# Transformer layer: pooling and state-space mixer, convolutional feed-forward, prompt plus samples

A Trainium2 kernel in Tile, and a series of changes to it. Each change is traced through the code, then its result is given.

The kernel runs one layer over 256 prompt and 32 sample tokens, with features on the 128 partitions and all 288 tokens on the free axis. Weights arrive through four rotating `raw` slots and are split by the scalar and vector engines into a high and a low part, and most products are three matmuls accumulated in a PSUM tile, mainly of tag `acc` (five slots), with helpers in tag `aux` (three slots). A first loop over the nine entries of `FIRST` transposes the input, starts the first projection and computes the token norms. The mixer follows, then the residual sum in `x1`, then the up and down projections. Tile derives the semaphores from tile accesses, and `pin` keeps chosen instructions in program order on their engine.

## The inputs

The reference program's inputs, by name, type and shape:

~~~text
x_prompt: float32 [1, 256, 2048]
x_sample: float32 [1, 32, 2048]
cache_pool: float32 [1, 1, 15, 1024]
state_ssd_conv: float32 [1, 1, 3, 2560]
state_ssd: float32 [1, 1, 32, 64, 128]
state_ffn_conv: float32 [1, 1, 2, 11264]
norm_mix_pre: float32 [1, 2048]
w_in: float32 [1, 2048, 5664]
w_pool: float32 [1, 4, 256, 256]
pool_scale: float32 [1, 1024]
ssd_conv_w: float32 [1, 4, 2560]
ssd_conv_b: float32 [1, 2560]
ssd_dt_bias: float32 [1, 32]
ssd_a_log: float32 [1, 32]
ssd_d: float32 [1, 32]
ssd_norm: float32 [1, 2048]
w_out: float32 [1, 3072, 2048]
norm_mix_post: float32 [1, 2048]
norm_ffn_pre: float32 [1, 2048]
w_up: float32 [1, 2048, 11264]
ffn_conv_w: float32 [1, 3, 11264]
ffn_conv_b: float32 [1, 11264]
w_down: float32 [1, 5632, 2048]
norm_ffn_post: float32 [1, 2048]
~~~

## The kernel

This version passes the check below. Parts that the changes do not touch are left out, as marked.

~~~python
from contextlib import ExitStack
import concourse.bass as bass
import concourse.tile as tile
from concourse import mybir
from concourse._compat import with_exitstack
from concourse.masks import make_identity
F32 = mybir.dt.float32
F32R = mybir.dt.float32r
AF = mybir.ActivationFunctionType
ALU = mybir.AluOpType
AX = mybir.AxisListType
PSUM = bass.MemoryType.PSUM
DRAM = bass.MemoryType.DRAM
P = 128
TC = {"schedule_with_timeline_sim": True}
D_MODEL = 2048
NP_ = 256
NS = 32
NT = NP_ + NS
D_POOL = 1024
D_SSD = 2048
CONV = 2560
HEADS = 32
D_FF = 5632
EPS = 1e-6
KD = D_MODEL // P
NX = D_SSD // P
NF = D_FF // P
NXC = CONV // P
NU = D_POOL // P
BLK = ((0, P), (P, P), (NP_, NS))
WINDOWS = (2, 4, 8, 16)
HALF = NF // 2
MW = 416
EVAC = 100
SUMS_AFTER = 2
XS_RATE = (0, 0, 1, 0, 1, 0, 1, 0)
Z_RATE = (1, 0, 1, 1, 0, 1, 1, 0)
TAIL = NT - P
NB = 512
FIRST = ((0, 1), (1, 1), (2, 2), (4, 2), (6, 2), (8, 2), (10, 2), (12, 2), (14, 2))
BUSY = 17
PARAMETERS = 5
SQUARES = 4
@with_exitstack
def body(
    ctx: ExitStack,
    tc: tile.TileContext,
    x_prompt,
# ... lines 50 to 82 left out
):
    nc = tc.nc
    act, dve, pool, pe, sp = nc.scalar, nc.vector, nc.gpsimd, nc.tensor, nc.sync
    def rows(ap):
        return ap.rearrange("o (t p) -> (o t) p", p=P)
    def rows3(ap):
        return ap.rearrange("o r (t p) -> (o r t) p", p=P)
    def rows4(ap):
        return ap.rearrange("o b r (t p) -> (o b r t) p", p=P)
    const = ctx.enter_context(tc.tile_pool(name="const", bufs=1))
    wpool = ctx.enter_context(tc.tile_pool(name="wpool", bufs=4))
    apool = ctx.enter_context(tc.tile_pool(name="apool", bufs=16))
    bpool = ctx.enter_context(tc.tile_pool(name="bpool", bufs=20))
    acc_ps = ctx.enter_context(tc.tile_pool(name="acc_ps", bufs=5, space=PSUM))
    aux_ps = ctx.enter_context(tc.tile_pool(name="aux_ps", bufs=3, space=PSUM))
    dram = ctx.enter_context(tc.tile_pool(name="dram", bufs=1, space=DRAM))
    def aux(shape, name):
        return aux_ps.tile(shape, F32, tag="aux", name=name)
    def atile(name):
        return apool.tile([P, 2, NT], F32R, tag="a", name=name)
    def btile(name):
        return bpool.tile([P, NT], F32, tag="b", name=name)
    def split_from(a, src, scale=None):
        if scale is None:
            act.activation(a[:, 0, :], src, AF.Copy)
            dve.tensor_tensor(a[:, 1, :], src, a[:, 0, :].bitcast(F32), op=ALU.subtract)
        else:
            return (
                act.activation(a[:, 0, :], src, AF.Copy, scale=scale),
                dve.scalar_tensor_tensor(
                    a[:, 1, :], src, scale, a[:, 0, :].bitcast(F32), op0=ALU.mult, op1=ALU.subtract
                ),
            )
    ahead = [0]
    pin = tc.keep_in_program_order
    def fetch_w(view, kb, nk, c0, nc_):
        raw = wpool.tile([P, nk, nc_], F32, tag="raw", name="raw")
        with tc.high_priority(offset=ahead[0]):
            if len(view.shape) == 4:
                for c in range(kb // 4, (kb + nk) // 4):
                    k = 4 * c - kb
                    sp.dma_start(out=raw[:, k : k + 4, :], in_=view[:, c, :, c0 : c0 + nc_])
            else:
                sp.dma_start(out=raw, in_=view[:, kb : kb + nk, c0 : c0 + nc_])
        return raw
    def split_w(raw, kb, nk, nc_, after=(), pin=None):
        out = []
        step = min(nk, 1024 // nc_)
        for k in range(0, nk, step):
            n = min(step, nk - k)
            hi = wpool.tile([P, n, nc_], F32R, tag="hi", name="whi")
            lo = wpool.tile([P, n, nc_], F32R, tag="lo", name="wlo")
            with ExitStack() as order:
                order.enter_context(tc.high_priority(offset=ahead[0]))
                for ins in after:
                    order.enter_context(tc.issue_after(ins.ins))
                ins = (
                    act.activation(hi, raw[:, k : k + n, :], AF.Copy),
                    dve.tensor_tensor(lo, raw[:, k : k + n, :], hi.bitcast(F32), op=ALU.subtract),
                )
                if pin:
                    for x in ins:
                        pin(x)
            out.append([(kb + k + i, hi[:, i, :], lo[:, i, :]) for i in range(n)])
        return out
    def split_narrow(raw, kb, nk, nc_):
        both = xin.tile([P, nk, 2, nc_], F32R, tag="both", bufs=4, name="both")
        pin(act.activation(both[:, :, 0, :], raw, AF.Copy))
        pin(dve.tensor_tensor(both[:, :, 1, :], raw, both[:, :, 0, :].bitcast(F32), op=ALU.subtract))
        return [(kb + k, both[:, k, :, :].rearrange("p r c -> p (r c)")) for k in range(nk)]
    def mm3(out, wh, wl, a, start, stop, then=lambda ins: ins):
        then(pe.matmul(out, wh, a[:, 0, :], start=start, stop=False))
        then(pe.matmul(out, wh, a[:, 1, :], start=False, stop=False))
        then(pe.matmul(out, wl, a[:, 0, :], start=False, stop=stop))
    def project(view, groups, acts, ksplit, before=None, done=None, spare=(), hold=(), behind=None):
        n_all = sum(-(-w // P) for _, w in groups)
        accs = [acc_ps.tile([P, NT], F32, tag="acc", name="acc") for m in range(n_all - len(spare))]
        accs.extend(spare)
        k_first, k_last = ksplit[0][0], ksplit[-1][0] + ksplit[-1][1] - 1
        after = before(*ksplit[0]) if before else None
        for i, (kb, n) in enumerate(ksplit):
            raws = [fetch_w(view, kb, n, c0, w) for c0, w in groups]
            nxt = None
            if before and i + 1 < len(ksplit):
                nxt = before(*ksplit[i + 1])
            m0 = 0
            for raw, (c0, w) in zip(raws, groups):
                parts = split_w(raw, kb, n, w, ((after or ()) if m0 else ()) + (hold if i else ()))
                for q, part in enumerate(parts):
                    for m in range(w // P):
                        c = slice(m * P, (m + 1) * P)
                        with ExitStack() as order:
                            if behind and part[-1][0] == k_last and m0 + m > SUMS_AFTER:
                                order.enter_context(tc.issue_after(behind[-1].ins))
                            for k, hi, lo in part:
                                mm3(accs[m0 + m], hi[:, c], lo[:, c], acts[k], k == k_first, k == k_last)
                        if done and i + 1 == len(ksplit) and q + 1 == len(parts):
                            done(m0 + m, accs[m0 + m])
                m0 += w // P
            after = nxt
        return accs
    def blocks_out(d, t, src, pool_):
        s = pool_.tile([P, NT], F32, tag="blocks", bufs=1, name="blocks")
        dve.transpose(s, src)
        dv = d[:, t * P : (t + 1) * P].rearrange("(j r) (i f) -> i r j f", r=32, f=32)
        for i in range(4):
            sp.dma_start(out=dv[i], in_=s[32 * i : 32 * (i + 1), :].rearrange("r (j f) -> r j f", f=32))
    K16 = [(0, 8), (8, 8)]
    ones = const.tile([P, P], F32, name="ones")
    pool.memset(ones, 1.0)
    start = ExitStack()
    xin = start.enter_context(tc.tile_pool(name="xin", bufs=1))
    busy = xin.tile([P, NT], F32R, name="busy")
    for o, n in BLK:
        pin(dve.tensor_copy(busy[:, o : o + n], ones[:, 0:n]))
    ident = const.tile([P, P], F32, name="ident")
    make_identity(nc, ident)
    xt = xin.tile([P, 9, 4, P], F32, name="xt")
    xpv = x_prompt.rearrange("o (b t) (c i w) -> i t (o b) c w", t=NS, i=4, w=P)
    xsv = x_sample.rearrange("o t (c i w) -> i t (o c) w", i=4, w=P)
    win = w_in.rearrange("o (c p j) w -> p (o c) j w", p=P, j=4)
    O_Z, O_X = D_POOL, D_POOL + D_SSD
    O_B, O_DT = O_X + D_SSD, O_X + CONV
    g_mix_pre = const.tile([P, KD], F32, name="g0")
    raws = []
    def sample_load(queue, c):
        for i in range(4):
            pin(queue.dma_start(out=xt[NS * i : NS * (i + 1), 8, c, :], in_=xsv[i][:, c, :]))
    def input_load(c):
        for i in range(4):
            pin(sp.dma_start(out=xt[NS * i : NS * (i + 1), 0:8, c, :], in_=xpv[i][:, :, c, :]))
    def first_load(kb, n):
        raw = wpool.tile([P, n, NB + HEADS], F32, tag="raw", name="raw")
        pin(sp.dma_start(out=raw, in_=win[:, kb // 4, kb % 4 : kb % 4 + n, O_B : O_B + NB + HEADS]))
        raws.append(raw)
    sample_load(act, slice(0, 1))
    pin(act.dma_start(
        out=g_mix_pre.rearrange("p (c j) -> p c j", j=4),
        in_=norm_mix_pre.rearrange("o (c p j) -> p (o c) j", p=P, j=4),
    ))
    input_load(0)
    for kb, n in FIRST[:3]:
        first_load(kb, n)
    sample_load(sp, slice(1, 4))
    input_load(1)
    first_load(*FIRST[3])
    input_load(2)
    input_load(3)
    tri = const.tile([P, P], F32, name="tri")
    pool.affine_select(
        out=tri, in_=ones, pattern=[[1, P]], compare_op=ALU.is_ge, fill=0.0, base=0, channel_multiplier=-1
    )
    eps_t = const.tile([P, 1], F32, name="eps_t")
    pool.memset(eps_t, EPS)
    warm = const.tile([P, 1], F32, name="warm")
    tc.keep_in_program_order(act.activation(warm, eps_t, AF.Copy))
    rec = const.tile([P, 16], F32, name="rec")
    for t in range(16):
        pool.memset(rec[:, t : t + 1], 1.0 / (t + 1))
    scan_one = const.tile([HEADS, NT], F32, name="scan_one")
# ... lines 243 to 245 left out
    sel = const.tile([HEADS, 2], F32, name="sel")
    pick = const.tile([HEADS, NX], F32, name="pick")
    id32 = ident[:HEADS, :HEADS]
    dve.tensor_reduce(sel, id32.rearrange("h (t r) -> h r t", r=2), axis=AX.X, op=ALU.add)
    dve.tensor_reduce(pick, id32.rearrange("h (t r) -> h t r", r=2), axis=AX.X, op=ALU.add)
    sel64 = const.tile([HEADS, 2, 64], F32, name="sel64")
    dve.tensor_copy(sel64, sel.unsqueeze(2).broadcast_to([HEADS, 2, 64]))
    NE = 4
    ebuf = []
    for i in range(NE):
        e = const.tile([P, 326], F32, name=f"ebuf{i}")
        pool.memset(e, 0.0)
        ebuf.append(e)
    pb_in = xin.tile([108, P], F32, name="pb_in")
    pool.dma_start(out=pb_in[0:60, :], in_=rows4(state_ssd_conv))
# ... lines 261 to 263 left out
    pa_in = xin.tile([124, P], F32, name="pa_in")
# ... lines 265 to 268 left out
    pc_in = xin.tile([120, P], F32, name="pc_in")
    pool.dma_start(out=pc_in, in_=rows4(cache_pool))
    hp = const.tile([HEADS, 3], F32, name="hp")
    for i, v in enumerate((ssd_dt_bias, ssd_a_log, ssd_d)):
        pool.dma_start(out=hp[:, i : i + 1], in_=v.rearrange("o h -> h o"))
    pf_in = xin.tile([NF * 2, 6, P], F32, name="pf_in")
    pool.dma_start(out=pf_in[:, 0:3, :], in_=ffn_conv_w.rearrange("o r (t p) -> t (o r) p", p=P))
    pool.dma_start(out=pf_in[:, 3, :], in_=rows(ffn_conv_b))
    pool.dma_start(
        out=pf_in[:, 4:6, :], in_=state_ffn_conv.rearrange("o b r (t p) -> t (o b r) p", p=P)
    )
    def columns(src, n, name):
        o = const.tile([P, n], F32, name=name)
        p_ = aux([P, n], "pt")
        pin(pe.transpose(p_, src, ident[:n, :n]))
        pin(dve.tensor_copy(o, p_))
        return o
    def parameters():
        pb = columns(pb_in, 108, "pb")
        g_mix_post = pb[:, 60:76]
        g_ffn_pre = pb[:, 76:92]
        g_ffn_post = pb[:, 92:108]
        pa = columns(pa_in, 124, "pa")
        pah = const.tile([P, 100], F32, name="pah")
        act.activation(pah, pa[:, 0:100], AF.Copy, scale=0.5)
        p_scale = pa[:, 100:108]
        g_ssd = const.tile([P, NX], F32, name="g_ssd")
        act.activation(g_ssd, pa[:, 108:124], AF.Copy, scale=0.5)
        pc = columns(pc_in, 120, "pc")
        pf = const.tile([P, 6, NF * 2], F32, name="pf")
        for i in range(0, 6, 3):
            p_ = aux([P, 3, NF * 2], "ptf")
            for j in range(3):
                pin(pe.transpose(p_[:, j, :], pf_in[:, i + j, :], ident[: NF * 2, : NF * 2]))
            pin(dve.tensor_copy(pf[:, i : i + 3, :], p_))
        return pb, pah, g_mix_post, g_ffn_pre, g_ffn_post, pa, p_scale, g_ssd, pc, pf
    xn = []
    xT = xin.tile([P, KD, NT], F32, name="xT")
    xT_d = dram.tile([D_MODEL, NT], F32, name="xT_d")
    def input_tile(t):
        pin(dve.transpose(
            xT[:, t, :].rearrange("p (b t) -> p b t", t=NS),
            xt[:, :, t // 4, :].rearrange("p b (f j) -> p b f j", j=4)[:, :, :, t % 4],
        ))
        a = atile("xn")
        for ins in split_from(a, xT[:, t, :], g_mix_pre[:, t : t + 1]):
            pin(ins)
        xn.append(a)
    busy_ps = aux([P, NT], "busy_ps")
    for _ in range(BUSY):
        pin(pe.matmul(busy_ps, busy[:, 0:P], busy, start=True, stop=True))
    prm = []
    ssum = xin.tile([P, 9], F32, name="ssum")
    junk = xin.tile([P, D_MODEL // 4], F32, name="junk")
    blocks = list(range(9))
    first = [acc_ps.tile([P, NT], F32, tag="acc", name="acc") for _ in range(5)]
    early = ExitStack()
    early.enter_context(tc.high_priority(offset=2000))
    def prepare(i):
        kb, n = FIRST[i]
        raw = raws.pop(0)
        for t in range(kb, kb + n):
            input_tile(t)
        (part,) = split_w(raw[:, :, :NB], kb, n, NB, pin=pin)
        narrow = split_narrow(raw[:, :, NB:], kb, n, HEADS)
        if i + 4 < len(FIRST):
            first_load(*FIRST[i + 4])
        if i >= SQUARES:
            for b in blocks[:3]:
                pin(act.activation(junk, xt[:, b].rearrange("p c w -> p (c w)"), AF.Square, accum_out=ssum[:, b : b + 1]))
            del blocks[:3]
        if i == PARAMETERS:
            prm.extend(parameters())
        return part, narrow
    ready = []
    for i in range(len(FIRST)):
        if not ready:
            ready.append(prepare(i))
        if i + 2 == len(FIRST):
            ready.append(prepare(i + 1))
        part, narrow = ready.pop(0)
        if i + 2 == len(FIRST):
            spots = xin.tile([P, 9, NS], F32, name="spots")
            sel4 = xin.tile([P, NS], F32, name="sel4")
            pin(dve.tensor_reduce(sel4, ident.rearrange("p (i t) -> p t i", i=4), axis=AX.X, op=ALU.add))
            pin(dve.tensor_tensor(
                spots, ssum.unsqueeze(2).broadcast_to([P, 9, NS]), sel4.unsqueeze(1).broadcast_to([P, 9, NS]), op=ALU.mult
            ))
            p_ = aux([P, NT], "prs")
            pin(pe.matmul(p_, ones, spots.rearrange("p b t -> p (b t)"), start=True, stop=True))
            rstd = const.tile([P, NT], F32, tag="spread", bufs=3, name="rstd")
            pin(act.activation(rstd, p_, AF.Sqrt, bias=eps_t, scale=1.0 / D_MODEL))
            pin(dve.reciprocal(rstd, rstd))
        if not i:
            (_, hi, lo), = part
            for w, r in ((hi, 0), (hi, 1), (lo, 0)):
                for m in range(4):
                    pin(pe.matmul(first[m], w[:, m * P : (m + 1) * P], xn[0][:, r, :], start=w is hi and not r, stop=False))
        else:
            for m in range(4):
                c = slice(m * P, (m + 1) * P)
                for k, hi, lo in part:
                    mm3(first[m], hi[:, c], lo[:, c], xn[k], False, k == KD - 1, pin)
        for k, both in narrow:
            o = first[4][: 2 * HEADS, :]
            pin(pe.matmul(o, both, xn[k][:, 0, :], start=k == 0, stop=False))
            pin(pe.matmul(o, both, xn[k][:, 1, :], start=False, stop=k == KD - 1))
    early.close()
    ahead[0] = 200
    sp.dma_start(
        out=xT_d.rearrange("(c p j) n -> p c j n", p=P, j=4), in_=xT.rearrange("p (c j) n -> p c j n", j=4)
    )
    pb, pah, g_mix_post, g_ffn_pre, g_ffn_post, pa, p_scale, g_ssd, pc, pf = prm
    start.close()
    mixer = ExitStack()
    mp = mixer.enter_context(tc.tile_pool(name="mixer", bufs=1))
    sc_stage = const.tile([P, 2, 3, NXC], F32, name="sc_stage")
    np_stage = const.tile([P, 2, 15, NU], F32, name="np_stage")
# ... lines 387 to 391 left out
    def conv_in(i, p_):
        e = ebuf[n_conv[0] % NE]
        n_conv[0] += 1
        with tc.high_priority(offset=EVAC):
            dve.tensor_tensor(e[:, 3:259], p_[:, :NP_], rstd[:, :NP_], op=ALU.mult)
            dve.tensor_tensor(e[:, 262:294], p_[:, NP_:], rstd[:, NP_:], op=ALU.mult)
        pool.tensor_copy(e[:, 259:262], hist_c[:, :, i])
        return e
    def conv_out(i, e, out):
        pool.tensor_copy(
            sc_stage[:, :, :, i], e[:, 256:326].rearrange("p (s c) -> p s c", c=35)[:, :, 0:3]
        )
        c = mp.tile([P, 291], F32, tag="conv", bufs=2, name="conv")
# ... lines 405 to 409 left out
        th = mp.tile([P, 291], F32, tag="tanh", bufs=2, name="tanh")
# ... lines 411 to 413 left out
    v = mp.tile([HEADS, NT], F32, tag="z", bufs=4, name="v")
    dve.tensor_tensor(v, first[4][:HEADS, :], rstd[:HEADS, :], op=ALU.mult)
    v_lo = mp.tile([HEADS, NT], F32, tag="sq", bufs=2, name="v_lo")
# ... lines 417 to 421 left out
    def htile(name, n=NT, tag=None):
        return mp.tile([HEADS, n], F32, tag=tag or name, name=name, bufs={"z": 4}.get(tag, 2) if tag else 1)
# ... lines 424 to 447 left out
    g = mp.tile([HEADS, 4, MW], F32, tag="m", bufs=2, name="g")[:, 0, :]
# ... lines 449 to 457 left out
    g_d = dram.tile([HEADS, MW], F32, name="g_d")
# ... lines 459 to 463 left out
    tok = mp.tile([P, 3, 2, HEADS], F32, name="tok")
    tokd = const.tile([P, 3, HEADS], F32, name="tokd")
# ... lines 466 to 479 left out
    dcol = const.tile([P, 2 * NX], F32, name="dcol")
# ... lines 481 to 486 left out
    b_d = dram.tile([NT, 2 * P], F32, name="b_d")
    cbt = mp.tile([P, 2, MW], F32, name="cbt")
# ... lines 489 to 505 left out
    def ssd_first(q):
        gb = mp.tile([P, 4, MW], F32, tag="gb", bufs=2, name="gb")
        sp.dma_start(out=gb, in_=g_d[4 * q : 4 * q + 4, :].unsqueeze(0).broadcast_to([P, 4, MW]))
        h0 = mp.tile([P, 2 * P], F32, tag="h0", bufs=2, name="h0")
# ... lines 510 to 514 left out
        h0t = mp.tile([P, 2, P], F32, tag="h0t", bufs=2, name="h0t")
        dve.transpose(h0t.rearrange("p i c -> p (i c)"), h0)
        ce = mp.tile([P, 4, NS], F32, tag="ce", bufs=2, name="ce")
# ... lines 518 to 521 left out
    def ssd_quad(q):
# ... lines 523 to 526 left out
        xk = mp.tile([P, 3, 2 * P], F32, tag="xk", bufs=1, name="xk")
# ... lines 528 to 530 left out
        xw = mp.tile([P, 3, 2 * P], F32, tag="xw", bufs=2, name="xw")
# ... lines 532 to 535 left out
        m = mp.tile([P, 4, MW], F32, tag="m", bufs=2, name="m")
# ... lines 537 to 565 left out
        for i in range(2):
            t = 2 * q + i
            dve.scalar_tensor_tensor(xs[t], xs[t], dcol[:, t : t + 1], ys[i], op0=ALU.mult, op1=ALU.add)
    def token_sums(p_, sq, first_, last_, pin=False):
        for b, o in enumerate((0, P, NT - P)):
            ins = pe.matmul(
                p_[:, b : b + 1], sq[:, o : o + P], ones[:, 0:1],
                start=first_ and b == 0, stop=last_ and b == 2, skip_group_check=True,
            )
            if pin:
                tc.keep_in_program_order(ins)
    def token_rstd(p_, scale, name):
        o = const.tile([P, 3], F32, tag="trs", bufs=2, name=name)
        act.activation(o, p_[:, 0:3], AF.Sqrt, bias=eps_t, scale=scale)
        dve.reciprocal(o, o)
        return o
    sums_at = []
    def spread(rs, name, pin=False, out=None):
        p_ = aux([P, NT], name) if out is None else out
        for b, (o, n) in enumerate(BLK):
            ins = pe.matmul(
                p_[:, o : o + n], rs[:, b : b + 1].broadcast_to([P, P]), ident[:, P - n :], start=True, stop=True
            )
            if pin:
                tc.keep_in_program_order(ins)
        return p_
    def rstd_all(sq, scale, name, pin=False):
        p_ = aux([P, NT], "psum_t")
        ins = pe.matmul(p_, ones, sq, start=True, stop=True)
        if pin:
            tc.keep_in_program_order(ins)
            sums_at.append(ins)
        with tc.high_priority(offset=800 if pin else 0):
            o = const.tile([P, NT], F32, tag="spread", bufs=3, name=name)
            act.activation(o, p_, AF.Sqrt, bias=eps_t, scale=scale)
            dve.reciprocal(o, o)
        return o
    def copy_out(p_, pool_, name):
        o = pool_.tile([P, NT], F32, tag="spread", bufs=3, name=name)
        act.activation(o, p_, AF.Copy)
        return o
    def sq_add(accum, src, pool_, first_):
        if first_:
            act.activation(accum, src, AF.Square)
        else:
            q = pool_.tile([P, NT], F32, tag="sq", bufs=2, name="sq")
            act.activation(q, src, AF.Square)
            pool.tensor_tensor(accum, accum, q, op=ALU.add)
    gsum = [mp.tile([P, NT], F32, tag="gsum", bufs=2, name="gsum") for _ in range(2)]
    zs = {}
    def gate_in(t, p_):
        z = mp.tile([P, NT], F32, tag="z", bufs=4, name="z")
        with tc.high_priority(offset=EVAC):
            dve.tensor_tensor(z, p_, rstd, op=ALU.mult)
        zs[t] = z
    def gate_silu(t):
        th = mp.tile([P, NT], F32, tag="tanh", bufs=2, name="tanh_z")
        act.activation(th, zs[t], AF.Tanh, scale=0.5)
        dve.scalar_tensor_tensor(zs[t], th, 1.0, zs[t], op0=ALU.add, op1=ALU.mult)
    def gate_mul(t):
        dve.tensor_tensor(xs[t], xs[t], zs[t], op=ALU.mult)
        sq_add(gsum[t // 8], xs[t], mp, t % 8 == 0)
    def xs_evac(i, ps):
        for j in range(2):
            xs_in[2 * i + j] = conv_in(2 * i + j, ps[j])
    def xs_conv(i):
        for j in range(2):
            o = btile("xs")
            conv_out(2 * i + j, xs_in[2 * i + j], o)
            blocks_out(xs_d, 2 * i + j, o, mp)
            xs.append(o)
    xs_d = dram.tile([NT, D_SSD], F32, name="xs_d")
# ... lines 638 to 642 left out
    def run_quads(n):
        for _ in range(n):
            if quads and 2 * quads[0] + 1 < len(xs):
                done[0] = 2 * quads[0] + 1
                ssd_quad(quads.pop(0))
    def run_gates():
        while gates and gates[0] in zs and gates[0] <= done[0]:
            gate_mul(gates.pop(0))
# ... lines 651 to 674 left out
    def state_out(stage, n, outs, pool_):
        for s in range(2):
            p_ = aux([n, P], "pso")
            pe.transpose(p_, stage[:, s, :], ident)
            o = pool_.tile([P, P], F32, tag="so", bufs=2, name="so")
            act.activation(o[:n, :], p_, AF.Copy)
            sp.dma_start(out=outs[s], in_=o[:n, :])
# ... lines 682 to 685 left out
    op_ = outp.enter_context(tc.tile_pool(name="outp", bufs=1))
    ubuf = []
    for i in range(4):
        e = op_.tile([P, 350], F32, name=f"ubuf{i}")
# ... lines 690 to 695 left out
    def pool_in(i, p_):
        u = u_of[i] = ubuf[n_u[0] % 4]
        n_u[0] += 1
        with tc.high_priority(offset=EVAC):
            dve.tensor_tensor(u[:, 15:271], p_[:, :NP_], rstd[:, :NP_], op=ALU.mult)
            dve.tensor_tensor(u[:, 286:318], p_[:, NP_:], rstd[:, NP_:], op=ALU.mult)
        pool.tensor_copy(u[:, 271:286], hist_u[:, :, i])
    def pool_tile(i):
# ... lines 704 to 709 left out
        while k < w:
            s = op_.tile([P, 318], F32, tag="win", bufs=3, name="win")
# ... lines 712 to 716 left out
        d = op_.tile([P, NT], F32, tag="dpool", bufs=2, name="dpool")
        dve.scalar_tensor_tensor(d[:, :NP_], cur[:, 15:271], 1.0 / w, u[:, 15:271], op0=ALU.mult, op1=ALU.subtract)
        dve.scalar_tensor_tensor(d[:, NP_:], cur[:, 286:318], 1.0 / w, u[:, 286:318], op0=ALU.mult, op1=ALU.subtract)
        a = op_.tile([P, 2, NT], F32R, tag="du", bufs=4, name="du")
# ... lines 721 to 723 left out
    def pool_group(i):
        raw = fetch_w(wpv, 2 * i, 2, 0, 256)
        wq = split_w(raw, 0, 2, 256)[0]
        for j in range(2):
            o = acc_ps.tile([P, NT], F32, tag="acc", name="acc")
            c = slice(j * P, (j + 1) * P)
            for k, hi, lo in wq:
                mm3(o, hi[:, c], lo[:, c], uin[2 * i + k], k == 0, k == 1)
            a = op_.tile([P, 2, NT], F32R, name=f"mixp{2 * i + j}")
            split_from(a, o, p_scale[:, 2 * i + j : 2 * i + j + 1])
            mix[2 * i + j] = a
# ... lines 735 to 752 left out
    xT = op_.tile([P, KD, NT], F32, name="xT2")
    x1 = []
    msum = op_.tile([P, NT], F32, name="msum")
# ... lines 756 to 758 left out
    def mix_out(p_):
# ... lines 760 to 763 left out
        else:
            q = op_.tile([P, NT], F32, name=f"msq{m}")
# ... lines 766 to 775 left out
    btok = op_.tile([P, 2, 3, P], F32, name="btok")
# ... lines 777 to 781 left out
    def state_in(t, spare=False):
        if spare:
            xw, a = btile("xw_p"), btile("xw_s")
            xp, xq, h = xw[:, : 2 * P], a[:, :P], a[:, P : 2 * P]
        else:
            a = op_.tile([P, 2, NT], F32R, tag="du", bufs=4, name="xw")
            a = a.rearrange("p r c -> p (r c)").bitcast(F32)
            xp, xq, h = a[:, : 2 * P], a[:, 2 * P : 3 * P], a[:, 3 * P : 4 * P]
        c = slice(t * P, (t + 1) * P)
        w = tokd[:, :, 2 * t : 2 * t + 2]
        pool.dma_start(out=xp.rearrange("p (b c) -> p b c", b=2), in_=xs_d[:NP_, c].rearrange("(b p) c -> p b c", p=P))
        pool.dma_start(out=xq, in_=xs_d[TAIL:, c])
        pool.dma_start(out=h, in_=h0v[:, t, :])
        for x_, w_, n in ((xp, w[:, 0:2, :], 2), (xq, w[:, 2:3, :], 1)) if spare else ((a[:, : 3 * P], w, 3),):
            o = x_.rearrange("p (b r q) -> p b r q", b=n, r=2)
            dve.tensor_tensor(o, o, w_.unsqueeze(3).broadcast_to([P, n, 2, 64]), op=ALU.mult)
        dve.tensor_scalar(h, h, dcol[:, NX + t : NX + t + 1], None, op0=ALU.mult)
        return xp, xq, h
    def state_mm(t, xp, xq, h, pin=False):
        gi = t // 8
        st = acc_ps.tile([P, 2, P], F32, tag="acc", name="pst")
        for o, x_, b in ((0, xp[:, :P], 0), (0, xp[:, P:], 1), (1, xq, 2)):
            ins = pe.matmul(st[:, o, :], x_, btok[:, gi, b, :], start=b != 1, stop=b != 0)
            if pin:
                tc.keep_in_program_order(ins)
        ho = op_.tile([P, 318], F32, tag="win", bufs=3, name="ho")[:, : 2 * P].rearrange("p (r c) -> p r c", r=2)
        act.activation(ho, st, AF.Copy)
        pool.tensor_tensor(ho[:, 1, :], ho[:, 1, :], h, op=ALU.add)
        sp.dma_start(out=hpv[:, t, :], in_=ho[:, 0, :])
        sp.dma_start(out=hsv[:, t, :], in_=ho[:, 1, :])
    LATE = NX - 6
    late_in = []
    def mix_before(g):
        def hook(kb, n):
            if g == 0 and kb == 0:
                pool_group(0)
            if g == 7 and kb == 0:
                token_sums(p_m, msum, True, False)
        return hook
    for grp in ((0, 1), (2,), (3,), (4,), (5,), (6,), (7,)):
        project(
            wov, [(256 * c, 256) for c in grp], mix, [(8, 8), (16, 8), (0, 8)],
            mix_before(grp[0]), lambda m, p_: mix_out(p_),
        )
        if grp[0] < 6:
            for t in range(LATE * (grp[0] - 2) // 4, LATE * (grp[0] - 1) // 4) if grp[0] else ():
                state_mm(t, *state_in(t))
        elif grp[0] == 6:
            late_in[:] = [state_in(t, t >= LATE + 4) for t in range(LATE, NX)]
        if grp[0] == 0:
            sp.dma_start(out=xT, in_=xT_d.rearrange("(k p) n -> p k n", p=P))
            state_out(sc_stage.rearrange("p s r t -> p s (r t)"), 60, (rows4(new_sconv_p), rows4(new_sconv_s)), op_)
            state_out(np_stage.rearrange("p s r t -> p s (r t)"), 120, (rows4(new_pool_p), rows4(new_pool_s)), op_)
    rm_t = token_rstd(p_m, 1.0 / D_MODEL, "rm")
    for t in range(LATE + 1, LATE + 2):
        state_mm(t, *late_in[t - LATE], pin=True)
    rm_p = spread(rm_t, "rm", pin=True)
    for t in range(LATE + 2, NX):
        state_mm(t, *late_in[t - LATE], pin=True)
    up_acc = [aux([P, NT], "acc_x") for _ in range(2)]
    hn = []
    late = []
    xsum = op_.tile([P, NT], F32, name="xsum")
    squares = {}
    for s in range(KD + 2):
        if s == 2:
            rm = copy_out(rm_p, const, "rm_")
        if s < KD:
            tc.keep_in_program_order(dve.tensor_tensor(x1[s], x1[s], rm_p if s < 3 else rm, op=ALU.mult))
            tc.keep_in_program_order(dve.tensor_tensor(x1[s], x1[s], xT[:, s, :], op=ALU.add))
        if 0 <= s - 1 < KD:
            t = s - 1
            a = atile("hn")
            hi = act.activation(a[:, 0, :], x1[t], AF.Copy, scale=g_ffn_pre[:, t : t + 1])
            lo = dve.scalar_tensor_tensor(
                a[:, 1, :], x1[t], g_ffn_pre[:, t : t + 1], a[:, 0, :].bitcast(F32),
                op0=ALU.mult, op1=ALU.subtract,
            )
            tc.keep_in_program_order(lo)
            if t == 0:
                late.extend((hi, lo))
            q = xsum if t == 0 else op_.tile([P, NT], F32, tag="sq", bufs=2, name="sq")
# ... lines 864 to 869 left out
    x1d = dram.tile([NT, D_MODEL], F32, name="x1d")
    outp.close()
    ffn = ExitStack()
    fp = ffn.enter_context(tc.tile_pool(name="ffn", bufs=1))
    wuv = w_up.rearrange("o (k p) c -> p (o k) c", p=P)
    wdv = w_down.rearrange("o (k p) c -> p (o k) c", p=P)
    fc_stage = fp.tile([P, 2, 2, 2 * NF], F32, name="fc_stage")
    nconv = [0]
    def fconv(i, p_):
# ... lines 879 to 888 left out
        c = fp.tile([P, 290], F32, tag="fc", bufs=6, name="fc")
# ... lines 890 to 894 left out
    def finish_pair(cg, cv):
        act.activation(cg, cg, AF.Silu)
        fr = fp.tile([P, NT], F32, tag="fr", bufs=2, name="fr")
        dve.tensor_tensor(fr[:, :NP_], cg[:, :NP_], cv[:, :NP_], op=ALU.mult)
        dve.tensor_tensor(fr[:, NP_:], cg[:, 258:], cv[:, 258:], op=ALU.mult)
        a = fp.tile([P, 2, NT], F32R, tag="fa", bufs=23, name="fa")
        split_from(a, fr)
        f.append(a)
    conv_ = {}
    def up(tiles, spare=()):
        each = [(kind, j0 + i) for kind, j0, n in tiles for i in range(n)]
        waiting = []
        def out(m, p_):
            waiting.append((each[m], p_))
            if not norm_2 and m == SUMS_AFTER:
                norm_2.append(rstd_all(xsum, 1.0 / D_MODEL, "r2", pin=True))
            while norm_2 and waiting:
                (kind, j), p_ = waiting.pop(0)
                conv_[kind, j] = fconv(kind * NF + j, p_)
        project(
# ... lines 915 to 918 left out
    def up_half(lo_, hi_):
        for j in range(lo_, hi_, 2):
            if j == 0:
                up(((0, 0, 2), (1, 0, 2), (0, 2, 2), (1, 2, 1)), up_acc)
            else:
                if j != 2:
                    up(((0, j, 2),))
                up(((1, j, 2),) if j != 2 else ((1, 3, 1),))
                for t in range(j - 2, j) if j <= KD else ():
                    blocks_out(x1d, t, x1[t], fp)
            for q in range(j, j + 2):
                finish_pair(conv_.pop((0, q)), conv_.pop((1, q)))
    part = []
    up_half(0, HALF)
    for m in range(0, KD, 2):
        for p_ in project(wdv[:, 0:HALF, :], [(m * P, 256)], f[:HALF], [(0, 8), (8, 8), (16, 6)]):
            o = btile("part")
            act.activation(o, p_, AF.Copy)
            part.append(o)
    up_half(HALF, NF)
    for s, o_ in enumerate((new_fconv_p, new_fconv_s)):
        p_ = aux([2 * NF, 2, P], "pfo")
        for r_ in range(2):
            pe.transpose(p_[:, r_, :], fc_stage[:, s, r_, :], ident)
        so = fp.tile([2 * NF, 2, P], F32, tag="fso", bufs=1, name="fso")
        act.activation(so, p_, AF.Copy)
        sp.dma_start(out=o_.rearrange("o b r (t p) -> t (o b r) p", p=P), in_=so)
    f2 = f[HALF:]
    fsum = fp.tile([P, NT], F32, tag="fc", bufs=6, name="fsum")
    tc.keep_in_program_order(act.activation(warm, eps_t, AF.Sqrt))
    xr = []
    for q in range(4):
        for b in range(2):
            t = apool.tile([P, 512], F32, tag="a", name="xr")
            sp.dma_start(out=t, in_=x1d[b * P : (b + 1) * P, 512 * q : 512 * (q + 1)])
            xr.append(t)
    xr_s = apool.tile([P, 512], F32, tag="a", name="xr_s")
    for q in range(4):
        sp.dma_start(out=xr_s[NS * q : NS * (q + 1), :], in_=x1d[NP_:NT, 512 * q : 512 * (q + 1)])
    ft = [apool.tile([P, 512], F32, tag="a", name="ft") for _ in range(6)]
    ft += [bpool.tile([P, NT], F32, tag="b", name="ft3") for _ in range(2)]
    ft_s = apool.tile([P, 512], F32, tag="a", name="ft_s")
    p_f = aux([P, 4], "psum_f")
    fd = dram.tile([NT, D_MODEL], F32, name="fd")
    def to_tokens(t):
        blocks_out(fd, t, part[t], fp)
        q, n = t // 4, (t % 4 + 1) * P
        if t % 4 == 3 or t == KD - 3:
            c = slice(512 * q, 512 * q + n)
            for b in range(2):
                sp.dma_start(out=ft[2 * q + b][:, :n], in_=fd[b * P : (b + 1) * P, c])
            sp.dma_start(out=ft_s[NS * q : NS * (q + 1), :n], in_=fd[NP_:NT, c])
    def first_sums(sq, first_):
        pin(pe.matmul(p_f[:, 0:1], sq[:, :P], ones[:, 0:1], start=first_, stop=not first_, skip_group_check=True))
    def other_sums(sq, first_):
        pin(pe.matmul(p_f[:, 1:2], sq[:, P:NP_], ones[:, 0:1], start=False, stop=False, skip_group_check=True))
        for q in range(4):
            pin(pe.matmul(
                p_f[NS * q : NS * q + NS, 2:3], sq[:, NP_:], ones[:, 0:1],
                start=False, stop=not first_ and q == 3, skip_group_check=True,
            ))
    def factors(c, name):
        o = const.tile([P, 3], F32, tag="trs", bufs=2, name=name)[:, c]
        pin(act.activation(o, p_f[:, c], AF.Sqrt, bias=eps_t, scale=1.0 / D_MODEL))
        pin(dve.reciprocal(o, o))
        return o
    def down_out(t, p_):
        dve.tensor_tensor(part[t], part[t], p_, op=ALU.add)
        sq_add(fsum, part[t], fp, t == 0)
        act.activation(part[t], part[t], AF.Copy, scale=g_ffn_post[:, t : t + 1])
    n_tok = [0]
    for m in range(0, KD - 2, 2):
        def hook(kb, n):
            if m and kb == 16:
                while n_tok[0] < m:
                    to_tokens(n_tok[0])
                    n_tok[0] += 1
# ... lines 996 to 999 left out
    A, B = KD - 2, KD - 1
    K22 = [(0, 8), (8, 8), (16, 6)]
    raws = [fetch_w(wdv[:, HALF:, :], kb, n, A * P, 256) for kb, n in K22]
    def one_tile(t):
        out = []
        for (kb, n), raw in zip(K22, raws):
            out += split_w(raw[:, :, (t - A) * P : (t - A + 1) * P], kb, n, P)[0]
        return out
    p_a = acc_ps.tile([P, NT], F32, tag="acc", name="acc")
# ... lines 1009 to 1014 left out
    last = [acc_ps.tile([P, 4 * P], F32, tag="acc", name="pft") for b in range(2)] + [aux([P, 2 * P], "pft")]
    p_b = [acc_ps.tile([P, 2, n], F32, tag="acc", name="acc") for n in (NT - P, P)]
    p_c = [aux([P, NT - P], "acc_c"), aux([P, P], "acc_c")]
    def tile_out(t, c, p_, sq):
        with tc.high_priority(offset=400):
            dve.tensor_tensor(part[t][:, c], part[t][:, c], p_, op=ALU.add)
            act.activation(sq[:, c], part[t][:, c], AF.Square)
            act.activation(part[t][:, c], part[t][:, c], AF.Copy, scale=g_ffn_post[:, t : t + 1])
    def turn(t, b):
        c = slice((t - A) * P, (t - A + 1) * P)
        if b == 2:
            pin(pe.matmul(last[2][P - NS :, c], part[t][:, NP_:], ident, start=True, stop=True))
        else:
            pin(pe.transpose(last[b][:, 2 * P + c.start : 2 * P + c.stop], part[t][:, b * P : (b + 1) * P], ident))
    def last_mm(r, k, hi, lo, c):
        if k == HALF - 1:
            for i, (w, x) in enumerate(((hi, 0), (hi, 1), (lo, 0))):
                pin(pe.matmul(p_c[r], w, f2[k][:, x, c], start=not i, stop=i == 2))
            return
        o, end = p_b[r], k == HALF - 2
        pin(pe.matmul(o, hi, f2[k][:, :, c], start=k == 0, stop=end, skip_group_check=True))
        pin(pe.matmul(o[:, 0, :], lo, f2[k][:, 0, c], start=False, stop=end, skip_group_check=True))
    def add_to(t, c, p_):
        return pin(dve.tensor_tensor(part[t][:, c], part[t][:, c], p_, op=ALU.add))
    sq = {t: fp.tile([P, NT], F32, tag="fr", bufs=2, name="fsq") for t in (A, B)}
# ... lines 1040 to 1063 left out
    def y_out(q, b, rf):
        x = xr[2 * q + b]
        pin(dve.scalar_tensor_tensor(x, ft[2 * q + b] if q < 3 else last[b], rf, x, op0=ALU.mult, op1=ALU.add))
        pin(sp.dma_start(out=y_prompt[0][b * P : (b + 1) * P, 512 * q : 512 * (q + 1)], in_=x))
# ... lines 1068 to 1077 left out
    p_y = acc_ps.tile([P, 512], F32, tag="acc", name="py_")
# ... lines 1079 to 1082 left out
    diag = fp.tile([P, P], F32, tag="fc", bufs=6, name="diag")
# ... lines 1084 to 1091 left out
_INS = [
# ... lines 1093 to 1097 left out
_OUTS = [
# ... lines 1099 to 1101 left out
def kernel(**inputs):
# ... lines 1103 to 1107 left out
    for name in _INS:
        a = _np.ascontiguousarray(inputs[name])
        arrays[f"in_{name}"] = a
        args.append(nc.dram_tensor(f"in_{name}", a.shape, mybir.dt.from_np(a.dtype), kind="ExternalInput").ap())
    for i, shape in enumerate(_OUTS):
        args.append(nc.dram_tensor(f"out_{i}", shape, F32, kind="ExternalOutput").ap())
# ... lines 1114 to 1118 left out
~~~

## The check

Each version is built for the chip and then run in the instruction-level simulator with its race detector on. The run must end, and the outputs must be finite and agree with the reference within bounds. A version can fail by a data race (a PSUM bank conflict among them), a semaphore race, a deadlock, NaN or inf, wrong values, a read of memory that it has not written, or a refusal by the build. The simulator fills memory that was never written with NaN and refuses most reads of bytes that still belong to an earlier tile. Tile gives a tile its slot at its first write; tiles of one tag take their slots in the order in which the code first writes them, while other ready work may be reordered; a deadlock over slots is found when the kernel is built.

## Change 1, to the kernel above

~~~diff
--- before.py
+++ after.py
@@ -39,7 +39,7 @@
 TAIL = NT - P
 NB = 512
 FIRST = ((0, 1), (1, 1), (2, 2), (4, 2), (6, 2), (8, 2), (10, 2), (12, 2), (14, 2))
-BUSY = 17
+BUSY = 14
 PARAMETERS = 5
 SQUARES = 4
 @with_exitstack
@@ -167,6 +167,12 @@
                 nxt = before(*ksplit[i + 1])
             m0 = 0
             for raw, (c0, w) in zip(raws, groups):
+                if w < P:
+                    for k, both in split_narrow(raw, kb, n, w, after or ()):
+                        o = accs[m0][: 2 * w, :]
+                        pe.matmul(o, both, acts[k][:, 0, :], start=k == k_first, stop=False)
+                        pe.matmul(o, both, acts[k][:, 1, :], start=False, stop=k == k_last)
+                    continue
                 parts = split_w(raw, kb, n, w, ((after or ()) if m0 else ()) + (hold if i else ()))
                 for q, part in enumerate(parts):
                     for m in range(w // P):
@@ -205,9 +211,9 @@
     O_B, O_DT = O_X + D_SSD, O_X + CONV
     g_mix_pre = const.tile([P, KD], F32, name="g0")
     raws = []
-    def sample_load(queue, c):
+    def sample_load(c):
         for i in range(4):
-            pin(queue.dma_start(out=xt[NS * i : NS * (i + 1), 8, c, :], in_=xsv[i][:, c, :]))
+            pin(act.dma_start(out=xt[NS * i : NS * (i + 1), 8, c, :], in_=xsv[i][:, c, :]))
     def input_load(c):
         for i in range(4):
             pin(sp.dma_start(out=xt[NS * i : NS * (i + 1), 0:8, c, :], in_=xpv[i][:, :, c, :]))
@@ -215,17 +221,17 @@
         raw = wpool.tile([P, n, NB + HEADS], F32, tag="raw", name="raw")
         pin(sp.dma_start(out=raw, in_=win[:, kb // 4, kb % 4 : kb % 4 + n, O_B : O_B + NB + HEADS]))
         raws.append(raw)
-    sample_load(act, slice(0, 1))
+    sample_load(slice(0, 1))
     pin(act.dma_start(
         out=g_mix_pre.rearrange("p (c j) -> p c j", j=4),
         in_=norm_mix_pre.rearrange("o (c p j) -> p (o c) j", p=P, j=4),
     ))
+    sample_load(slice(1, 4))
     input_load(0)
-    for kb, n in FIRST[:3]:
+    for kb, n in FIRST[:4]:
+        if kb == 4:
+            input_load(1)
         first_load(kb, n)
-    sample_load(sp, slice(1, 4))
-    input_load(1)
-    first_load(*FIRST[3])
     input_load(2)
     input_load(3)
     tri = const.tile([P, P], F32, name="tri")
@@ -235,7 +241,6 @@
     eps_t = const.tile([P, 1], F32, name="eps_t")
     pool.memset(eps_t, EPS)
     warm = const.tile([P, 1], F32, name="warm")
-    tc.keep_in_program_order(act.activation(warm, eps_t, AF.Copy))
     rec = const.tile([P, 16], F32, name="rec")
     for t in range(16):
         pool.memset(rec[:, t : t + 1], 1.0 / (t + 1))
@@ -280,8 +285,8 @@
     def columns(src, n, name):
         o = const.tile([P, n], F32, name=name)
         p_ = aux([P, n], "pt")
-        pin(pe.transpose(p_, src, ident[:n, :n]))
-        pin(dve.tensor_copy(o, p_))
+        pe.transpose(p_, src, ident[:n, :n])
+        dve.tensor_copy(o, p_)
         return o
     def parameters():
         pb = columns(pb_in, 108, "pb")
@@ -299,8 +304,8 @@
         for i in range(0, 6, 3):
             p_ = aux([P, 3, NF * 2], "ptf")
             for j in range(3):
-                pin(pe.transpose(p_[:, j, :], pf_in[:, i + j, :], ident[: NF * 2, : NF * 2]))
-            pin(dve.tensor_copy(pf[:, i : i + 3, :], p_))
+                pe.transpose(p_[:, j, :], pf_in[:, i + j, :], ident[: NF * 2, : NF * 2])
+            dve.tensor_copy(pf[:, i : i + 3, :], p_)
         return pb, pah, g_mix_post, g_ffn_pre, g_ffn_post, pa, p_scale, g_ssd, pc, pf
     xn = []
     xT = xin.tile([P, KD, NT], F32, name="xT")
@@ -324,8 +329,7 @@
     first = [acc_ps.tile([P, NT], F32, tag="acc", name="acc") for _ in range(5)]
     early = ExitStack()
     early.enter_context(tc.high_priority(offset=2000))
-    def prepare(i):
-        kb, n = FIRST[i]
+    for i, (kb, n) in enumerate(FIRST):
         raw = raws.pop(0)
         for t in range(kb, kb + n):
             input_tile(t)
@@ -334,31 +338,11 @@
         if i + 4 < len(FIRST):
             first_load(*FIRST[i + 4])
         if i >= SQUARES:
-            for b in blocks[:3]:
+            for b in blocks[:2]:
                 pin(act.activation(junk, xt[:, b].rearrange("p c w -> p (c w)"), AF.Square, accum_out=ssum[:, b : b + 1]))
-            del blocks[:3]
+            del blocks[:2]
         if i == PARAMETERS:
             prm.extend(parameters())
-        return part, narrow
-    ready = []
-    for i in range(len(FIRST)):
-        if not ready:
-            ready.append(prepare(i))
-        if i + 2 == len(FIRST):
-            ready.append(prepare(i + 1))
-        part, narrow = ready.pop(0)
-        if i + 2 == len(FIRST):
-            spots = xin.tile([P, 9, NS], F32, name="spots")
-            sel4 = xin.tile([P, NS], F32, name="sel4")
-            pin(dve.tensor_reduce(sel4, ident.rearrange("p (i t) -> p t i", i=4), axis=AX.X, op=ALU.add))
-            pin(dve.tensor_tensor(
-                spots, ssum.unsqueeze(2).broadcast_to([P, 9, NS]), sel4.unsqueeze(1).broadcast_to([P, 9, NS]), op=ALU.mult
-            ))
-            p_ = aux([P, NT], "prs")
-            pin(pe.matmul(p_, ones, spots.rearrange("p b t -> p (b t)"), start=True, stop=True))
-            rstd = const.tile([P, NT], F32, tag="spread", bufs=3, name="rstd")
-            pin(act.activation(rstd, p_, AF.Sqrt, bias=eps_t, scale=1.0 / D_MODEL))
-            pin(dve.reciprocal(rstd, rstd))
         if not i:
             (_, hi, lo), = part
             for w, r in ((hi, 0), (hi, 1), (lo, 0)):
@@ -373,6 +357,20 @@
             o = first[4][: 2 * HEADS, :]
             pin(pe.matmul(o, both, xn[k][:, 0, :], start=k == 0, stop=False))
             pin(pe.matmul(o, both, xn[k][:, 1, :], start=False, stop=k == KD - 1))
+        if i + 2 == len(FIRST):
+            for b in blocks:
+                pin(act.activation(junk, xt[:, b].rearrange("p c w -> p (c w)"), AF.Square, accum_out=ssum[:, b : b + 1]))
+            spots = xin.tile([P, 9, NS], F32, name="spots")
+            sel4 = xin.tile([P, NS], F32, name="sel4")
+            pin(dve.tensor_reduce(sel4, ident.rearrange("p (i t) -> p t i", i=4), axis=AX.X, op=ALU.add))
+            pin(dve.tensor_tensor(
+                spots, ssum.unsqueeze(2).broadcast_to([P, 9, NS]), sel4.unsqueeze(1).broadcast_to([P, 9, NS]), op=ALU.mult
+            ))
+            p_ = aux([P, NT], "prs")
+            pin(pe.matmul(p_, ones, spots.rearrange("p b t -> p (b t)"), start=True, stop=True))
+            rstd = const.tile([P, NT], F32, tag="spread", bufs=3, name="rstd")
+            pin(act.activation(rstd, p_, AF.Sqrt, bias=eps_t, scale=1.0 / D_MODEL))
+            pin(dve.reciprocal(rstd, rstd))
     early.close()
     ahead[0] = 200
     sp.dma_start(
~~~

The change flattens prepare into the loop over FIRST, moves the remaining squares and the rstd computation behind that step's matmuls, unpins the parameter transposes, moves all sample loads to the act queue, and shortens the warm-up. Two things are to be checked: whether all nine columns of ssum are written before spots reads them, and whether the unpinned parameter tiles and prs obtain aux slots without a circular wait.

`blocks` starts as nine indices and `SQUARES` is 4. Steps 4, 5, 6 and 7 each square two of them, which writes columns 0 to 7 of `ssum`. In step 7, where `i + 2 == len(FIRST)`, `for b in blocks` finds only 8 left and writes that column before `spots` is traced. The read on the vector engine depends on all nine writes. `blocks` is not emptied, so step 8 squares block 8 again, after `spots` in code order, from unchanged `xt`. All nine columns are in place.

The aux tiles are first written in this order: `busy_ps`, three `pt`, two `ptf`, then `prs`. With three slots, `prs` waits for earlier ones to be freed. `busy_ps` has no reader and ends with its fourteenth matmul. Each parameter tile ends with its `dve.tensor_copy`. Its transposes read `ident` and staging tiles such as `pb_in`, `pc_in` and `pf_in`, traced before the loop; none reads `ssum`, `spots` or `rstd`. Unpinned, they have no pin of their own that holds them behind earlier instructions either. `prs` waits on them and they never wait on `prs`, so no circle forms.

The branch added to `project` hands `split_narrow` five arguments where it takes four, so reaching it would raise an error. In the kernel above a group narrower than `P` would get no matmul, since `range(w // P)` is empty, and its accumulator would stay unwritten. That kernel passes and no group width is altered, so the branch is not reached.

Verdict: it passes the check.

Result: the version passed the check.

## Change 2, to the kernel above

~~~diff
--- before.py
+++ after.py
@@ -829,7 +829,7 @@
         elif grp[0] == 6:
             late_in[:] = [state_in(t, t >= LATE + 4) for t in range(LATE, NX)]
         if grp[0] == 0:
-            sp.dma_start(out=xT, in_=xT_d.rearrange("(k p) n -> p k n", p=P))
+            sp.dma_start(out=xT, in_=xT_d)
             state_out(sc_stage.rearrange("p s r t -> p s (r t)"), 60, (rows4(new_sconv_p), rows4(new_sconv_s)), op_)
             state_out(np_stage.rearrange("p s r t -> p s (r t)"), 120, (rows4(new_pool_p), rows4(new_pool_s)), op_)
     rm_t = token_rstd(p_m, 1.0 / D_MODEL, "rm")
@@ -960,6 +960,7 @@
     ft_s = apool.tile([P, 512], F32, tag="a", name="ft_s")
     p_f = aux([P, 4], "psum_f")
     fd = dram.tile([NT, D_MODEL], F32, name="fd")
+    pin = tc.keep_in_program_order
     def to_tokens(t):
         blocks_out(fd, t, part[t], fp)
         q, n = t // 4, (t % 4 + 1) * P
~~~

The change passes xT_d to the reload of xT without the rearrange, and binds pin again to tc.keep_in_program_order before to_tokens. Two things are to be checked: whether the reload is an accepted transfer that puts row k * P + p of xT_d at xT[p, k, :], and whether pin names the same function for every closure that uses it before and after the new line.

`xT` is `[P, KD, NT]`, 128 by 16 by 288, and `xT_d` is `[D_MODEL, NT]`, 2048 by 288. The element counts agree, so nothing is left unpaired and the whole tile is written. The destination lists p first, then k; the source lists its rows in sequence. Taken element by element, `xT[p, k, :]` receives row 16 * p + k, where the old view delivered row 128 * k + p. The two agree only where 15 * p = 127 * k, at (0, 0) and (127, 15): two rows of 2048.

`pin` is one variable of `body`, already bound to `tc.keep_in_program_order`. The second binding gives the same method, and `split_w` uses its own parameter, so the pinned order is unchanged.

The reader is `dve.tensor_tensor(x1[s], x1[s], xT[:, s, :], op=ALU.add)`. `x1[s]` holds features s * 128 + p, as `blocks_out(x1d, t, x1[t], fp)` stores them. Every feature but those two thus gets another feature's residual, finite but misplaced. It reaches `hn`, the up projection and its convolution state, and through `x1d` and `xr` the layer output, which are all wrong.

Verdict: it gives wrong values.

Result: the version gave wrong values.

~~~text
output 0 (1, 256, 2048): relative error 1.072e+00 (under 2e-2 is asked for); farthest at (0, 55, 431): -5.9057464599609375 for 2.914247989654541
output 1 (1, 32, 2048): relative error 1.066e+00 (under 2e-2 is asked for); farthest at (0, 30, 635): -5.790045261383057 for 3.726627826690674
output 2 (1, 1, 15, 1024): relative error 2.995e-06 (under 2e-2 is asked for); farthest at (0, 0, 7, 355): 3.7879152297973633 for 3.78794527053833
output 3 (1, 1, 15, 1024): relative error 2.665e-06 (under 2e-2 is asked for); farthest at (0, 0, 1, 648): 3.2350356578826904 for 3.2350549697875977
output 4 (1, 1, 3, 2560): relative error 1.896e-06 (under 2e-2 is asked for); farthest at (0, 0, 2, 320): -2.439537525177002 for -2.4395501613616943
[cut]
~~~

## Change 3, on top of change 1

~~~diff
--- before.py
+++ after.py
@@ -167,12 +167,6 @@
                 nxt = before(*ksplit[i + 1])
             m0 = 0
             for raw, (c0, w) in zip(raws, groups):
-                if w < P:
-                    for k, both in split_narrow(raw, kb, n, w, after or ()):
-                        o = accs[m0][: 2 * w, :]
-                        pe.matmul(o, both, acts[k][:, 0, :], start=k == k_first, stop=False)
-                        pe.matmul(o, both, acts[k][:, 1, :], start=False, stop=k == k_last)
-                    continue
                 parts = split_w(raw, kb, n, w, ((after or ()) if m0 else ()) + (hold if i else ()))
                 for q, part in enumerate(parts):
                     for m in range(w // P):
@@ -228,12 +222,10 @@
     ))
     sample_load(slice(1, 4))
     input_load(0)
-    for kb, n in FIRST[:4]:
-        if kb == 4:
-            input_load(1)
+    for i, (kb, n) in enumerate(FIRST):
+        if i > 2 and kb % 4 == 0:
+            input_load(kb // 4)
         first_load(kb, n)
-    input_load(2)
-    input_load(3)
     tri = const.tile([P, P], F32, name="tri")
     pool.affine_select(
         out=tri, in_=ones, pattern=[[1, P]], compare_op=ALU.is_ge, fill=0.0, base=0, channel_multiplier=-1
~~~

The change drops the narrow branch of project and issues all nine first_load calls before the loop, interleaved with input_load, while the loop keeps its own first_load calls. Two things are to be checked: whether the pinned sp loads, sharing four raw slots, can all proceed without waiting on work that waits on them, and whether each raws.pop(0) returns the weights of its own FIRST entry.

Before the loop the sp order is `input_load(0)`, loads 0 to 2, `input_load(1)`, loads 3 and 4, `input_load(2)`, loads 5 and 6, `input_load(3)`, loads 7 and 8. Loads 0 to 3 fill the four `raw` slots; load j then needs the tile of step j - 4 to have been split. `input_load(2)` stands behind load 4 and so behind the splits of step 0. `input_load(3)` stands behind load 6 and so behind the splits of step 2. The squares of step 4, which read all four chunks of `xt`, are the first to need either. The splits take hi and lo slots freed by matmuls four steps earlier. Every wait points to an earlier step.

The loop appends five more loads, for i = 0 to 4, as tiles 9 to 13. Tiles 9 to 12 wait at most for the splits of steps 5 to 8. Tile 13 waits at most for tile 9, which no instruction reads and which is free once its own DMA is done. No step waits for these five.

`raws` holds the nine entries in `FIRST` order, followed by the repeats. Nine calls of `raws.pop(0)` take exactly the first nine, so each step gets its own weights.

Verdict: it passes the check.

Result: the version passed the check.
